# A change to a kernel

A Trainium2 kernel in Tile for eight cores. Each change is traced through the code before it is run; then its result is given, and at the end why.

## The inputs

From the reference program:

~~~python
D_MODEL = 1024
BATCH = 1
SEQ = 1024
DEPTH = 1
D_PLE = 256
RWKV_WIDTH = D_MODEL // 2
HEAD_SIZE = 64
N_HEADS = RWKV_WIDTH // HEAD_SIZE
POOL_WIDTH = D_MODEL - RWKV_WIDTH
POOL_WINDOWS = (2, 4, 8, 16)
N_POOL_GROUPS = len(POOL_WINDOWS)
POOL_GROUP = POOL_WIDTH // N_POOL_GROUPS
DECAY_LORA = 64
AAA_LORA = 64
GATE_LORA = 128
RWKV_SPLITS = (RWKV_WIDTH, 2 * RWKV_WIDTH, 3 * RWKV_WIDTH, 3 * RWKV_WIDTH + DECAY_LORA, 3 * RWKV_WIDTH + DECAY_LORA + AAA_LORA)
RWKV_IN = 3 * RWKV_WIDTH + DECAY_LORA + AAA_LORA + GATE_LORA
IN_WIDTH = RWKV_IN + POOL_WIDTH
D_FF = -(-8 * D_MODEL // (3 * 256)) * 256
ALPHA = (2.0 * DEPTH) ** 0.25
BETA = (8.0 * DEPTH) ** -0.25
LN_EPS = 1e-5
GN_EPS = 1e-5 * HEAD_SIZE
kernel_name = 'hybrid_rwkv7_pool_deepnorm'
~~~

The reference program's inputs, by name, type and shape, before any split over the cores:

~~~text
x: bfloat16 [1, 1024, 1024]
p: bfloat16 [1, 1, 1024, 256]
ln_in_g: bfloat16 [1024]
ln_in_b: bfloat16 [1024]
w_in: bfloat16 [1, 1024, 2304]
mu_shift: bfloat16 [1, 1792]
w0: bfloat16 [1, 512]
wl_up: bfloat16 [1, 64, 512]
a0: bfloat16 [1, 512]
al_up: bfloat16 [1, 64, 512]
gl_up: bfloat16 [1, 128, 512]
k_k: bfloat16 [1, 512]
k_a: bfloat16 [1, 512]
r_k: bfloat16 [1, 8, 64]
lnx_g: bfloat16 [1, 512]
lnx_b: bfloat16 [1, 512]
pool_w: bfloat16 [1, 4, 128, 128]
pool_scale: bfloat16 [1, 512]
w_out: bfloat16 [1, 1024, 1024]
ln1_g: bfloat16 [1, 1024]
ln1_b: bfloat16 [1, 1024]
ffn_gate: bfloat16 [1, 1024, 2816]
ffn_up: bfloat16 [1, 1024, 2816]
ffn_down: bfloat16 [1, 2816, 1024]
pl_proj: bfloat16 [1, 256, 1024]
pl_gate: bfloat16 [1, 1024, 1024]
ln2_g: bfloat16 [1, 1024]
ln2_b: bfloat16 [1, 1024]
~~~

## The kernel

This version passes the check below. Parts that the changes do not touch are left out, as marked.

~~~python
import ml_dtypes
import numpy as np
import concourse.bass as bass
from concourse import mybir
from concourse.kernels.custom_comms.mesh import tile_mesh_alltoall_device
from concourse.libnrt import PhysicalAddress, get_dma_mask_from_physical, logical_to_physical_core_id
from contextlib import ExitStack
AF = mybir.ActivationFunctionType
OP = mybir.AluOpType
BF = mybir.dt.bfloat16
F32 = mybir.dt.float32
ALL = ("core_a", "core_b", "hbm")
GROUPS = [list(range(8))]
CDEC = float(np.exp(-0.5))
ALPHA = float(2.0 ** 0.25)
LN_EPS = 1e-5
GN_EPS = 1e-5 * 64
NFF = 22
LEVELS = (2, 4, 8, 16, 32)
WIDE = ("ident", "rst", "up_s", "up_i", "cen", "ones")
HALF = ("id64", "us64", "u1", "l2", "l4", "l8", "l16", "l32")
KO = (0, 4, 1, 5, 2, 6, 3, 7)
# ... lines 23 to 43 left out
    def upper(b):
        return ((s // (2 * b)) == (t // (2 * b))) & ((t // b) % 2 == 1) & ((s // b) % 2 == 0)
# ... lines 46 to 71 left out
def kernel(tc, ins, outs):
    nc = tc.nc
    out = outs[0]
    V, A, G, PE, SP = nc.vector, nc.scalar, nc.gpsimd, nc.tensor, nc.sync
# ... lines 76 to 79 left out
    NT = tab.shape[1]
# ... lines 81 to 84 left out
    def cm(h, j):
        return (j // 2) * 4 + h * 2 + (j % 2)
    with ExitStack() as top:
# ... lines 88 to 92 left out
        masks = cp.tile([128, NT], BF, name="masks")
        wz = cp.tile([128, 512], BF, name="wz")
        V.memset(wz[:], 0.5)
        def warm(n, t):
            for _ in range(n):
                PE.matmul(t, lhsT=wz[:, 0:128], rhs=wz[:, 0:t.shape[-1]], start=True, stop=True)
        def mk(n):
            if n in WIDE:
                o = WIDE.index(n) * 128
                return masks[:, o:o + 128]
            o = len(WIDE) * 128 + HALF.index(n) * 64
            return masks[:, o:o + 64]
        ident = mk("ident")
        A.preload_act_table_set("natural_log_exp_and_others")
        xo = f1.tile([128, 1024], BF, name="xo")
        SP.dma_start(out=xo[:, 0:512], in_=ins["x"][0, :, 0:512])
        A.dma_start(out=xo[:, 512:1024], in_=ins["x"][0, :, 512:1024])
        vrA = f1.tile([18, 128], BF, name="vrA")
# ... lines 111 to 115 left out
        wsl = f1.tile([128, 8, 448], BF, name="wsl")
# ... lines 117 to 121 left out
        mub = f1.tile([128, 1, 64], BF, name="mub")
        for i_, o_ in ((0, 512),):
            SP.dma_start(out=mub[:, i_, :], in_=ins["mu_shift"][0:1, bass.ds(pid * 64 + o_, 64)].to_broadcast([128, 64]))
        wsh = f1.tile([128, 1, 8, 64], BF, name="wsh")
        vrB = f1.tile([10, 128], BF, name="vrB")
        vrC = fa.tile([20, 128], BF, name="vrC")
        def dup(r, n):
            return vrB[r:r + n, :].rearrange("j (h c) -> j h c", h=2)
        wal = cp.tile([128, 64], BF, name="wal")
# ... lines 131 to 142 left out
        glt = cp.tile([128, 64], BF, name="glt")
        lgx = cp.tile([128, 64], BF, name="lgx")
        lbx = cp.tile([128, 64], BF, name="lbx")
        bandt = cp.tile([128, 4, 128], BF, name="bandt")
        edget = cp.tile([128, 2, 4, 16], BF, name="edget")
        vecA = cp.tile([128, 18], F32, name="vecA")
        derl = cp.tile([128, 2], F32, name="derl")
        vec = cp.tile([128, 30], F32, name="vec")
        der = cp.tile([128, 16], F32, name="der")
        ybT = cp.tile([128, 4, 128], BF, name="ybT")
        ycat = cp.tile([128, 8, 64], BF, name="ycat")
        ysend = cp.tile([128, 8, 64], BF, name="ysend")
        pin = cp.tile([128, 256], BF, name="pin")
        plp = cp.tile([128, 2, 1024], BF, name="plp")
        hTo = cp.tile([128, 8, 130], BF, name="hTo")
        G.memset(hTo[:, :, 0:2], 0.0)
        hTa = cp.tile([128, 8, 128], BF, name="hTa")
        zs = cp.tile([128, 3, 2, 256], BF, name="zs")
        lgg = cp.tile([128, 8, 64], BF, name="lgg")
        bvg = cp.tile([128, 8, 64], BF, name="bvg")
        epsg = cp.tile([128, 1], F32, name="epsg")
        V.memset(epsg[:], GN_EPS)
        epsl = cp.tile([128, 1], F32, name="epsl")
        V.memset(epsl[:], LN_EPS)
        ln15 = cp.tile([128, 1], F32, name="ln15")
        V.memset(ln15[:], 15.0 * float(np.log(2.0)))
        rst = fa.tile([128, 4, 128], BF, name="rst")
        G.tensor_copy(out=rst[:], in_=mk("rst").unsqueeze(1).to_broadcast([128, 4, 128]))
        def ln_stats(halves, pool, tagp):
            st = pool.tile([128, 2, 6], F32, name=tagp + "st")
            mv = pool.tile([128, 2], F32, name=tagp + "mv")
            rs = pool.tile([128, 1], F32, name=tagp + "rs")
            nb = pool.tile([128, 1], F32, name=tagp + "nb")
            for q in range(2):
                V.bn_stats(out=st[:, q, :], in_=halves[q])
            V.bn_aggr(out=mv[:], in_=st[:])
            A.activation(rs[:], mv[:, 1:2], AF.Ln, bias=epsl[:])
            A.activation(rs[:], rs[:], AF.Exp, scale=-0.5)
            V.scalar_tensor_tensor(out=nb[:], in0=mv[:, 0:1], scalar=-1.0, in1=rs[:], op0=OP.mult, op1=OP.mult)
            return rs, nb
# ... lines 183 to 197 left out
        hTe = [f1.tile([128, 8, 4, 130], BF, name="hTe%d" % i) for i in range(2)]
        lsend = f1.tile([128, 2, 130], BF, name="lsend")
        lg = fa.tile([128, 8, 2, 130], BF, name="lg")
        pm = top.enter_context(tc.psum_pool(name="pm", bufs=1))
        def bank(shape, dt=F32, nm="b"):
            return pm.tile(shape, dt, name=nm, tag="ps", bufs=6)
        def bank2(shape, dt=F32, nm="c"):
            return pm.tile(shape, dt, name=nm, tag="psq", bufs=2)
        UN = {"k": (256, 8), "r": (320, 7), "v": (384, 9)}
        zp = {n: bank([128, 2, 256], F32, "z" + n) for n in UN}
        ACTE, PEE, DVEE = mybir.EngineType.Activation, mybir.EngineType.PE, mybir.EngineType.DVE
        zwarm = zp["v"][:].rearrange("p a b -> p (a b)")
        with tc.manual_schedule(engines={ACTE, PEE, DVEE}):
# ... lines 211 to 215 left out
            xh = f1.tile([128, 1024], BF, name="xh")
# ... lines 217 to 225 left out
            t1l = f1.tile([128, 2, 128], F32, name="t1l")
# ... lines 227 to 237 left out
            def vrows(r_, n_, o_):
                vps = bank2([128, 32], BF, "vps2")
                PE.transpose(vps[:, 0:n_], r_[:], ident[0:n_, 0:n_])
                V.tensor_copy(out=vec[:, o_:o_ + n_], in_=vps[:, 0:n_])
# ... lines 242 to 248 left out
        PLE = mybir.EngineType.Pool
        order = ExitStack()
        order.enter_context(tc.manual_schedule(engines={PLE}))
        wu = wp.tile([128, 8, 512], BF, name="wu", offset=16384 + 67584)
# ... lines 253 to 263 left out
        wout = wp.tile([128, 8, 1024], BF, name="wout", offset=0)
        gate = [wp.tile([128, 8, 1408], BF, name="gate%d" % i, offset=16384 + i * 22528) for i in range(2)]
        up = [wp.tile([128, 8, 1408], BF, name="up0", offset=16384 + 45056)]
        seed = hTe[1][0:1, 0, 0, 2:3]
        hTl = cp.tile([128, 8, 32], BF, name="hTl")
# ... lines 269 to 271 left out
        poolw = cp.tile([128, 4, 128], BF, name="poolw")
# ... lines 273 to 282 left out
        def halo(piece):
            V.tensor_copy(out=hTe[piece][:, 1:8, :, 1], in_=hTe[piece][:, 0:7, :, 129])
        def zmm(n, piece, which=(0, 1), ks=range(4)):
            col = UN[n][0]
            taps = 2 if n == "k" else 1
            for tap in which[:taps]:
                for k in ks:
                    kk_ = piece * 4 + k
                    lt = wsl[:, kk_, col:col + 64] if tap == 0 else wsh[:, 0, kk_, :]
                    for q in range(2):
                        for h in range(2):
                            c0 = q * 4 + h * 2
                            PE.matmul(zp[n][64 * h:64 * h + 64, q, :], lhsT=lt, rhs=hTe[piece][:, c0:c0 + 2, k, 2 - tap:130 - tap], start=(piece == 0 and tap == 0 and k == 0 and q == 0), stop=(piece == 1 and tap == taps - 1 and k == 3 and q == 1))
        E32 = ("thw", "cs", "nrm", "csm")
        def ta(shape, dt, nm):
            if nm in ("sq", "rn", "rk"):
                return fa.tile(shape, dt, name=nm, tag="e16", bufs=2)
            if nm in E32:
                return fa.tile(shape, dt, name=nm, tag="e32", bufs=4)
            return fa.tile(shape, dt, name=nm)
# ... lines 303 to 330 left out
        def c4(t):
            return t[:].rearrange("p (a b) -> p a b", a=4)
        t1s = {}
        t2s = {}
        def shift_a(n):
            vi = UN[n][1]
            ps = zp[n]
            t1s[n] = t1 = fa.tile([128, 2, 256], F32, name="t1", tag="t1", bufs=1)
            t2s[n] = t_ = fa.tile([128, 2, 256], BF, name="t2", tag="t2", bufs=1)
            G.memset(t_[0:64, 0, 0:1], 0.0)
            A.activation(t1[:], ps[:], AF.Identity, scale=der[:, vi:vi + 1])
        def shift_b(n):
            vi = UN[n][1]
            ps, t_ = zp[n], t2s[n]
            A.activation(t_[:, :, 1:256], ps[:, :, 0:255], AF.Identity, scale=vec[:, vi:vi + 1])
            A.activation(t_[64:128, :, 0], ps[0:64, :, 255], AF.Identity, scale=vec[0:64, vi:vi + 1])
            A.activation(t_[0:64, 1, 0:1], ps[64:128, 0, 255:256], AF.Identity, scale=vec[64:128, vi:vi + 1])
        def shift_g(n):
            u = list(UN).index(n)
            G.tensor_tensor(out=zs[:, u], in0=t1s[n][:], in1=t2s[n][:], op=OP.add)
        R2 = (slice(0, 64), slice(64, 128))
        def half(n, k):
            return mk(n).unsqueeze(1).to_broadcast([128, k, 64])
        LTd = ta([128, 8, 64], BF, "LTd")
        LTo = ta([64, 8, 64], BF, "LTo")
        U = fa.tile([128, 8, 64], BF, name="U", tag="U", bufs=2)
        M = fa.tile([128, 8, 64], BF, name="M", tag="M", bufs=2)
        bks = {}
        def bscores(jp):
            bks[jp] = bk = [bank([128, 2, 128]) for _ in range(2)]
            for m in range(2):
                for h in range(2):
                    j = jp * 2 + m
                    hs = R2[h]
                    PE.matmul(bk[h][0:64, m, 0:128], lhsT=bn[hs, j, 0:64], rhs=aq[hs, j, 0, :], start=True, stop=True)
                    PE.matmul(bk[h][64:128, m, 0:64], lhsT=bn[hs, j, 64:128], rhs=aq[hs, j, 0, 64:128], start=True, stop=True)
        def bevac(jp):
            gs = slice(jp * 4, jp * 4 + 4)
            for h in range(2):
                c0 = cm(h, jp * 2)
                V.tensor_tensor(out=LTd[:, c0:c0 + 2, :], in0=bks[jp][h][:, :, 0:64], in1=half("us64", 2), op=OP.mult)
            V.tensor_tensor(out=LTd[:, gs, :], in0=LTd[:, gs, :], in1=half("id64", 4), op=OP.add)
            V.tensor_tensor(out=U[:, gs, :], in0=LTd[:, gs, :], in1=half("u1", 4), op=OP.mult)
            ps = bank2([128, 4, 64])
            for i in range(4):
                for r in R2:
                    PE.matmul(ps[r, i, :], lhsT=U[r, jp * 4 + i, :], rhs=mk("id64")[r, :], start=True, stop=True)
            A.copy(M[:, gs, :], ps[:])
        uT = cp.tile([128, 2, 512], BF, name="uT")
        ups = {}
        def umm(ks):
            if 0 in ks:
                ups[0] = bank2([128, 512], F32, "ups")
            for k in ks:
                PE.matmul(ups[0][:], lhsT=hTo[:, k, 2:130], rhs=wu[:, k, :], start=(k == 0), stop=(k == 7))
        def uhalo():
            ups[1] = bank([128, 512], F32, "uph")
            for a in range(2):
                for j in range(4):
                    PE.matmul(ups[1][32 * j:32 * j + 32, :], lhsT=hTl[:, 2 * j + a, :], rhs=wu[:, 2 * j + a, :], start=(a == 0), stop=(a == 1), tile_position=(0, 32 * j))
        with tc.manual_schedule(engines={ACTE, PEE, DVEE}):
# ... lines 392 to 437 left out
            QS = (slice(0, 256), slice(256, 512))
# ... lines 439 to 469 left out
        def bc_load(nm, pool, **kw):
            t = pool.tile([128, 1024], BF, name="bc_" + nm, **kw)
            if nm.startswith("ln1"):
                G.tensor_copy(out=t[0:1, 0:1], in_=ycat[0:1, 0, 0:1])
            SP.dma_start(out=t[:], in_=ins[nm][0].unsqueeze(0).to_broadcast([128, 1024]))
            bc[nm] = t
        gv = ins["ffn_gate"][0].rearrange("(k p) c -> p k c", p=128)
        uv = ins["ffn_up"][0].rearrange("(k p) c -> p k c", p=128)
        def w_load(wt, src, q):
            SP.dma_start(out=wt[q // 2][:, :, (q % 2) * 704:(q % 2) * 704 + 704], in_=src[:, :, q * 704:q * 704 + 704])
        def w_part(wt, src, lo, hi, k0=0, k1=8):
            SP.dma_start(out=wt[1][:, k0:k1, lo:hi], in_=src[:, k0:k1, 1408 + lo:1408 + hi])
# ... lines 482 to 497 left out
        def t2(shape, dt, nm):
            return f2.tile(shape, dt, name=nm)
# ... lines 500 to 510 left out
        PT = t2([128, 8, 64], BF, "PT")
# ... lines 512 to 519 left out
        dF = fa.tile([64, 8, 64], F32, name="dF", tag="e32", bufs=4)
        G.tensor_tensor(out=dF[:], in0=ident[0:64, 0:64].unsqueeze(1).to_broadcast([64, 8, 64]), in1=f64[:].unsqueeze(2).to_broadcast([64, 8, 64]), op=OP.mult)
        def level(M, U, b, f1_, f2_, f3_, fpe):
            last = b == 32
            X = fa.tile([128, 8, 64], BF, name="X", tag="X", bufs=2)
            M2 = fa.tile([128, 8, 64], BF, name="M2", tag="M", bufs=2)
            U2 = U6 if last else fa.tile([128, 8, 64], BF, name="U2", tag="U", bufs=2)
# ... lines 527 to 559 left out
        def none():
            pass
        kb = {}
        def kscores(jp, h):
            kb[jp, h] = bk = bank2([128, 2, 256])
            for m in range(2):
                j = jp * 2 + m
                PE.matmul(bk[:, m, :], lhsT=kt[R2[h], j, :], rhs=aq[R2[h], j, :, :].rearrange("p a b -> p (a b)"), start=True, stop=True)
        def amask(jp, h):
            c0 = cm(h, jp * 2)
            V.tensor_tensor(out=AkT[:, c0:c0 + 2, :], in0=kb[jp, h][:, :, 0:128], in1=up_s.to_broadcast([128, 2, 128]), op=OP.mult)
        def qmask(jp, h):
            c0 = cm(h, jp * 2)
            A.copy(QkT[:, c0:c0 + 2, :], kb[jp, h][:, :, 128:256])
            G.tensor_tensor(out=QkT[:, c0:c0 + 2, :], in0=QkT[:, c0:c0 + 2, :], in1=up_i.to_broadcast([128, 2, 128]), op=OP.mult)
        qb = {}
        def qscores(jp, h):
            qb[jp, h] = bk = bank2([128, 2, 128])
            for m in range(2):
                j = jp * 2 + m
                PE.matmul(bk[:, m, :], lhsT=bn[R2[h], j, :], rhs=aq[R2[h], j, 1, :], start=True, stop=True)
        def bmask(jp, h):
            c0 = cm(h, jp * 2)
            V.tensor_tensor(out=QbT[:, c0:c0 + 2, :], in0=qb[jp, h][:], in1=up_i.to_broadcast([128, 2, 128]), op=OP.mult)
        def totok(src, dst, cen=False, late=False):
            ps = bank([128, 4, 128], F32 if cen else BF, "tk")
            for j in range(4):
                if cen:
                    PE.matmul(ps[:, j, :], lhsT=src[:, j, :], rhs=mk("cen"), start=True, stop=True)
                else:
                    PE.transpose(ps[:, j, :], src[:, j, :], ident)
            def evac(q, cpy=A.copy):
                cpy(dst[:, q * 4:q * 4 + 4, :].rearrange("p (h m) c -> p m h c", h=2), ps[:, 2 * q:2 * q + 2, :].rearrange("p m (h c) -> p m h c", h=2))
            if late:
                return evac
            for q in range(2):
                evac(q)
        vz4 = vz.rearrange("p (a b) -> p a b", a=4)
        def gatep():
            psg = bank([128, 8, 64])
            for c in range(8):
                PE.matmul(psg[:, c, :], lhsT=sgd[:, c, :], rhs=glt[:], start=True, stop=True)
            A.copy(gtok[:], psg[:])
        def bonus():
            for h in range(2):
                psb = bank([128, 8])
                for j in range(4):
                    c = cm(h, j)
                    PE.matmul(psb[:, c:c + 1], lhsT=rk[R2[h], j * 128:(j + 1) * 128], rhs=ones[R2[h], :], start=True, stop=True)
                A.copy(bon[:].rearrange("p (q h m) -> p q h m", q=2, h=2)[:, :, h], psb[:].rearrange("p (q h m) -> p q h m", q=2, h=2)[:, :, h])
        order.enter_context(tc.manual_schedule(engines={ACTE, PEE, DVEE}))
        yex = ExitStack()
        ycc = yex.enter_context(tc.collective(replica_groups=GROUPS, shared_outs=[ycat[:]], sems=1))
        if True:
            def vshift():
                shift_b("v")
                shift_g("v")
            M, U = level(M, U, 2, none, none, lambda: (umm(range(6, 8)), shift_a("v"), A.copy(uT[:, 0, :], ups[0][:]), V.scalar_tensor_tensor(out=rk[:], in0=rz, scalar=vec[:, 6:7], in1=k2[:], op0=OP.mult, op1=OP.mult)), lambda: (vrows(vrC, 20, 10), totok(aq[:, :, 0, :], ga[:, :, 1, :])))
            G.tensor_copy(out=bandt[:, :, 0:16], in_=edget[:, 0])
            for j in range(4):
                G.tensor_scalar(out=bh[:, j, :], in0=bn[:, j, :], scalar1=ff[:, j:j + 1], scalar2=None, op0=OP.mult)
            M, U = level(M, U, 4, lambda: V.tensor_copy(out=uT[:, 1, :], in_=ups[1][:]), lambda: amask(0, 0), lambda: (qmask(0, 0), vshift()), lambda: (uhalo(), kscores(0, 0)))
            for j in range(4):
                G.tensor_scalar(out=kh[:, j, :], in0=kt[:, j, :], scalar1=ff[:, j:j + 1], scalar2=None, op0=OP.mult)
            G.memset(PT[64:128], 0.0)
            G.memset(QhT[64:128], 0.0)
            M, U = level(M, U, 8, lambda: bmask(0, 0), lambda: amask(0, 1), lambda: (qmask(0, 1), gatep()), lambda: (kscores(0, 1), qscores(0, 0)))
            M, U = level(M, U, 16, lambda: bmask(0, 1), lambda: amask(1, 0), lambda: (qmask(1, 0), totok(vz4, vcen[:], True)), lambda: (kscores(1, 0), qscores(0, 1)))
            M, U = level(M, U, 32, lambda: bmask(1, 0), none, none, lambda: (kscores(1, 1), qscores(1, 0)))
            G.tensor_tensor(out=lgg[:], in0=gtok[:], in1=lgx[:].unsqueeze(1).to_broadcast([128, 8, 64]), op=OP.mult)
            dT = t2([128, 4, 128], BF, "dT")
            def pool_band():
                psd = bank([128, 4, 128], F32, "psd")
                for g in range(4):
                    PE.matmul(psd[:, g, :], lhsT=uT[:, 0, g * 128:g * 128 + 128], rhs=bandt[:, g, :], start=(g == 0), stop=False)
                for g in range(4):
                    PE.matmul(psd[:, g, 0:16], lhsT=uT[:, 1, g * 128:g * 128 + 128], rhs=edget[:, 1, g, :], start=False, stop=(g == 3))
                return psd
            cols = ((0, 512), (512, 768), (768, 1024))
            def hmix(n):
                lo, hi = cols[n]
                mix.append((bank if n < 2 else bank2)([128, hi - lo], F32, "mixp"))
                for k in range(lo // 128, hi // 128):
                    PE.matmul(mix[n][:, k * 128 - lo:k * 128 - lo + 128], lhsT=hTa[:, k, :], rhs=ident, start=(k * 128 == lo), stop=False)
            mix = []
            X = fa.tile([128, 8, 64], BF, name="X6", tag="X", bufs=2)
            psX = [bank([128, 4, 64]) for _ in range(2)]
            for g in range(2):
                for i in range(4):
                    PE.matmul(psX[g][64:128, i, :], lhsT=LTo[:, g * 4 + i, :], rhs=M[0:64, g * 4 + i, :], start=True, stop=True)
            V.tensor_copy(out=X[64:128, 0:4, :], in_=psX[0][64:128])
            A.copy(X[64:128, 4:8, :], psX[1][64:128])
            bonus()
            amask(1, 1)
            qmask(1, 1)
            psU = []
            for g in range(2):
                psU.append(bank([128, 4, 64]))
                for i in range(4):
                    c = g * 4 + i
                    PE.matmul(psU[g][0:64, i, :], lhsT=X[64:128, c, :], rhs=U[64:128, c, 64:128], start=True, stop=True)
                if g == 0:
                    eb = totok(bh[:], btok[:], late=True)
            psA = []
            for g in range(2):
                psA.append(bank([128, 4, 64]))
                for i in range(4):
                    c = g * 4 + i
                    PE.matmul(psA[g][:, i, :], lhsT=AkT[:, c, :], rhs=vcen[:, c, :], start=True, stop=True)
            V.tensor_copy(out=U[0:64, 0:4, 64:128], in_=psU[0][0:64])
            A.copy(U[0:64, 4:8, 64:128], psU[1][0:64])
            V.tensor_copy(out=ga[:, 0:4, 0, :], in_=psA[0][:])
            A.copy(ga[:, 4:8, 0, :], psA[1][:])
            eb(0)
            eb(1)
            ek_ = totok(kh[:], ktok[:], late=True)
            vev = totok(vz4, vtok[:], late=True)
            for q in range(2):
                vev(q, lambda o, i: V.tensor_copy(out=o, in_=i))
            ua = t2([128, 8, 2, 64], BF, "ua")
            for g in range(2):
                ps = bank([128, 4, 128])
                for i in range(4):
                    c = g * 4 + i
                    PE.matmul(ps[:, i, :], lhsT=U[:, c, :], rhs=ga[:, c].rearrange("p a b -> p (a b)"), start=True, stop=True)
                if g == 1:
                    ek_(0)
                    ek_(1)
                (V.tensor_copy if g == 0 else A.copy)(ua[:, g * 4:g * 4 + 4].rearrange("p c a b -> p c (a b)"), ps[:])
            qscores(1, 1)
            bmask(1, 1)
            psd = pool_band()
            def pmap(g):
                gs = slice(max(g * 4, 1), g * 4 + 4)
                psp = bank([64, 4, 64])
                for c in range(gs.start, gs.stop):
                    PE.matmul(psp[:, c - g * 4, :], lhsT=ua[:, c, 1, :], rhs=btok[:, c, :], start=True, stop=True)
                V.tensor_tensor(out=PT[0:64, gs], in0=psp[:, gs.start - g * 4:4], in1=dF[:, gs], op=OP.add)
            def qhat(cs_):
                ps = bank([64, 4, 128], F32, "qh")
                for i, c in enumerate(cs_):
                    h, j = (c % 4) // 2, (c // 4) * 2 + c % 2
                    PE.matmul(ps[:, i, :], lhsT=ua[:, c, 1, :], rhs=QbT[:, c, :], start=True, stop=False)
                    PE.matmul(ps[:, i, :], lhsT=ident[:, R2[h]], rhs=aq[:, j, 1, :], start=False, stop=True)
                A.copy(QhT[0:64, cs_.start:cs_.stop, :], ps[:, 0:len(cs_), :])
            ssq = t2([128, 8], F32, "ssq")
            ysq = fa.tile([128, 8, 64], F32, name="ysq", tag="e32", bufs=4)
            yc = fa.tile([128, 8, 64], BF, name="yc", tag="e16", bufs=2)
            psos = {}
            def gn_square(lo, hi):
                if hi - lo == 1:
                    A.activation(ysq[:, lo], psos[lo][:, 0], AF.Square, accum_out=ssq[:, lo:hi])
                else:
                    A.activation(ysq[:, lo:hi], psos[lo][:], AF.Square)
            def gn_sum(lo, hi):
                V.tensor_reduce(out=ssq[:, lo:hi], in_=ysq[:, lo:hi], axis=mybir.AxisListType.X, op=OP.add)
            def gn_rs(lo, hi):
                A.activation(ssq[:, lo:hi], ssq[:, lo:hi], AF.Ln, bias=epsg[:], scale=1.0 / 64)
                A.activation(ssq[:, lo:hi], ssq[:, lo:hi], AF.Exp, scale=-0.5)
            def gn_gain(lo, hi):
                V.tensor_tensor(out=yc[:, lo:hi], in0=psos[lo][:], in1=lgg[:, lo:hi], op=OP.mult)
            def gn_out(e, lo, hi, between=None):
                e.tensor_tensor(out=yc[:, lo:hi], in0=yc[:, lo:hi], in1=ssq[:, lo:hi].unsqueeze(2).to_broadcast([128, hi - lo, 64]), op=OP.mult)
                if between:
                    between()
                e.tensor_tensor(out=ysend[:, lo:hi], in0=yc[:, lo:hi], in1=bvg[:, lo:hi], op=OP.add)
            Ss = {}
            psq = {}
            def base(c):
                if c < 7:
                    psq[c] = bank2([128, 64], F32, "psq")
                    PE.matmul(psq[c][:], lhsT=ktok[:, c:c + 2, :].rearrange("p a b -> p (a b)"), rhs=vcen[:, c, :], start=True, stop=False)
                    PE.matmul(psq[c][:], lhsT=btok[:, c:c + 2, :].rearrange("p a b -> p (a b)"), rhs=ua[:, c, 0, :], start=False, stop=(c == 0))
            def state(c):
                Ss[c] = Sn = f2.tile([128, 64], BF, name="S", tag="S", bufs=7)
                if c:
                    PE.matmul(psq[c][:], lhsT=PT[:, c:c + 2, :].rearrange("p a b -> p (a b)"), rhs=Ss[c - 1][:], start=False, stop=True)
                V.tensor_copy(out=Sn[:], in_=psq[c][:])
                if c:
                    base(c + 1)
            def opart(lo, hi):
                pso = bank([128, hi - lo, 64], F32, "pso")
                psos[lo] = pso
                for c in range(lo, hi):
                    PE.matmul(pso[:, c - lo, :], lhsT=QkT[:, c, :], rhs=vcen[:, c, :], start=(c == lo), stop=False)
                    PE.matmul(pso[:, c - lo, :], lhsT=QbT[:, c, :], rhs=ua[:, c, 0, :], start=False, stop=False)
            def spart(c, lo, hi):
                PE.matmul(psos[lo][:, c - lo, :], lhsT=QhT[:, c, :], rhs=Ss[c - 1][:], start=False, stop=(c == hi - 1))
            def ymix(k):
                for n, (lo, hi) in enumerate(cols):
                    PE.matmul(mix[n][:], lhsT=ybT[:, k, :], rhs=wout[:, 4 + k, lo:hi], start=False, stop=False)
            G.tensor_tensor(out=bvg[:], in0=vtok[:], in1=bon[:].unsqueeze(2).to_broadcast([128, 8, 64]), op=OP.mult)
            G.tensor_tensor(out=bvg[:], in0=bvg[:], in1=lbx[:].unsqueeze(1).to_broadcast([128, 8, 64]), op=OP.add)
            G.tensor_tensor(out=bvg[:], in0=bvg[:], in1=gtok[:], op=OP.mult)
            base(0)
            state(0)
            pmap(0)
            base(1)
            hmix(0)
            A.copy(dT[:], psd[:])
            state(1)
            pmap(1)
            state(2)
            qhat(range(1, 4))
            hmix(1)
            state(3)
            psy = bank([128, 4, 128], F32, "psy")
            for g in range(4):
                PE.matmul(psy[:, g, :], lhsT=poolw[:, g, :], rhs=dT[:, g, :], start=True, stop=True)
            def yb(gs):
                for g in gs:
                    A.activation(ybT[:, g, :], psy[:, g, :], AF.Identity, scale=vec[:, 10 + g:11 + g])
            opart(0, 4)
            for c in range(1, 4):
                spart(c, 0, 4)
            yb(range(2))
            gn_square(0, 4)
            state(4)
            qhat(range(4, 6))
            state(5)
            gn_sum(0, 4)
            yb(range(2, 4))
            qhat(range(6, 8))
            gn_rs(0, 4)
            state(6)
            gn_gain(0, 4)
            opart(4, 6)
            spart(4, 4, 6)
            spart(5, 4, 6)
            opart(6, 7)
            spart(6, 6, 7)
            gn_square(4, 6)
            gn_sum(4, 6)
            gn_square(6, 7)
            gn_out(G, 0, 4)
            opart(7, 8)
            spart(7, 7, 8)
            hmix(2)
            ymix(0)
            ymix(1)
            pps = bank2([128, 2, 128], BF, "ppT")
            for k in range(2):
                PE.transpose(pps[:, k, :], pin[:, k * 128:(k + 1) * 128], ident)
            pT = cp.tile([128, 2, 128], BF, name="pT")
            ymix(2)
            ymix(3)
            gn_gain(4, 6)
            gn_gain(6, 7)
            gn_square(7, 8)
            gn_gain(7, 8)
            gn_rs(4, 8)
            up.append(wp.tile([128, 8, 1408], BF, name="up1", offset=16384 + 67584))
            gn_out(V, 4, 8, lambda: G.tensor_copy(out=up[1][0:1, 0, 0:1], in_=yc[0:1, 4, 0:1]))
            A.copy(pT[:], pps[:])
            pqs = []
            def pproj(n):
                pqs.append(bank2([128, 512], F32, "ppp"))
                warm(2 * n, pqs[n][:])
                for k in range(2):
                    PE.matmul(pqs[n][:], lhsT=pT[:, k, :], rhs=plp[:, k, n * 512:n * 512 + 512], start=(k == 0), stop=(k == 1))
            pp = cp.tile([128, 1024], BF, name="pp")
            pproj(0)
            A.copy(pp[:, 0:512], pqs[0][:])
            yinc = ycc.remote_dma_broadcast_einops(ycat[:], ysend[:], remote_sem=ycc.sems[0], rearrange="R P S F -> S P R F")
            fbs.close()
            fas.close()
            for o_ in (512, 960):
                G.tensor_copy(out=up[1][0:1, 0, o_:o_ + 1], in_=ysend[0:1, 0, 0:1])
            G.tensor_copy(out=gate[1][0:1, 2, 0:1], in_=ysend[0:1, 0, 0:1])
            for o_ in (256, 1024):
                G.tensor_copy(out=gate[1][0:1, 0, o_:o_ + 1], in_=ysend[0:1, 0, 0:1])
            ycc.wait_inc(ycc.sems[0], yinc, acquire=[ycat[:]])
            yex.close()
        with tc.sbuf_pool(name="back", bufs=1, reuse_waits="tile") as bp:
            w_part(up, uv, 0, 512)
            w_part(gate, gv, 0, 256, 2, 8)
            for glo, ghi, lo, hi in ((256, 1024, 512, 960), (1024, 1408, 960, 1408)):
                w_part(gate, gv, glo, ghi)
                w_part(up, uv, lo, hi)
            down = bp.tile([128, NFF, 1024], BF, name="down")
            if True:
                yps = [bank([128, 2, 128], BF, "yps") for _ in range(2)]
                yaT = bp.tile([128, 4, 128], BF, name="yaT")
                for k in range(4):
                    PE.transpose(yps[k // 2][:, k % 2, :], ycat[:, 2 * k:2 * k + 2, :].rearrange("p a b -> p (a b)"), ident)
                V.tensor_copy(out=yaT[:, 0:2], in_=yps[0][:])
                A.copy(yaT[:, 2:4], yps[1][:])
                for n, (lo, hi) in enumerate(cols):
                    for k in range(4):
                        PE.matmul(mix[n][:], lhsT=yaT[:, k, :], rhs=wout[:, k, lo:hi], start=False, stop=(k == 3))
                bc_load("ln1_g", bp)
                bc_load("ln1_b", bp)
                plg = wp.tile([128, 8, 1024], BF, name="plg", offset=0)
                SP.dma_start(out=plg[:], in_=ins["pl_gate"][0].rearrange("(k p) c -> p k c", p=128))
                x1 = bp.tile([128, 1024], BF, name="x1", tag="x1", bufs=1)
                st1 = bp.tile([128, 3, 6], F32, name="st1")
                mv1 = bp.tile([128, 2], F32, name="mv1")
                rs1 = bp.tile([128, 1], F32, name="rs1")
                nb1 = bp.tile([128, 1], F32, name="nb1")
                for n in range(3):
                    V.bn_stats(out=st1[:, n, :], in_=mix[n][:])
                V.bn_aggr(out=mv1[:], in_=st1[:])
                A.activation(rs1[:], mv1[:, 1:2], AF.Ln, bias=epsl[:])
                A.activation(rs1[:], rs1[:], AF.Exp, scale=-0.5)
                V.scalar_tensor_tensor(out=nb1[:], in0=mv1[:, 0:1], scalar=-1.0, in1=rs1[:], op0=OP.mult, op1=OP.mult)
                for lo, hi in ((0, 256), (256, 512)):
                    V.tensor_scalar(out=x1[:, lo:hi], in0=mix[0][:, lo:hi], scalar1=mv1[:, 0:1], scalar2=rs1[:], op0=OP.subtract, op1=OP.mult)
                    A.activation(x1[:, 512 + lo:512 + hi], mix[1][:, lo:hi] if lo < 256 else mix[2][:], AF.Identity, bias=nb1[:], scale=rs1[:])
                G.tensor_copy(out=down[0:1, 0, :].rearrange("p (q c) -> p q c", q=2)[:, :, 0], in_=x1[0:1, 0:2])
                for f, c in ((11, 0), (11, 512), (17, 512), (20, 512)):
                    G.tensor_copy(out=down[0:1, f, c:c + 1], in_=x1[0:1, 0:1])
                dv = ins["ffn_down"][0].rearrange("(k p) c -> p k c", p=128)
                cuts = ((0, 512), (512, 896), (896, 1024))
                for f0, f1_ in ((0, 11), (11, 22)):
                    SP.dma_start(out=down[:, f0:f1_, 0:512], in_=dv[:, f0:f1_, 0:512])
                for f0, f1_ in ((0, 11), (11, 17), (17, 20), (20, 22)):
                    SP.dma_start(out=down[:, f0:f1_, 512:1024], in_=dv[:, f0:f1_, 512:1024])
                h1T = bp.tile([128, 8, 128], BF, name="h1T")
                pproj(1)
                transpose_affine(x1, h1T, vec, 14, 22, KO, (0, 1, 2, 3))
                A.copy(pp[:, 512:1024], pqs[1][:])
                hb = bp.tile([128, 1024], BF, name="hb")
                G.tensor_tensor(out=hb[:], in0=x1[:], in1=bc["ln1_g"][:], op=OP.mult)
                G.tensor_tensor(out=hb[:], in0=hb[:], in1=bc["ln1_b"][:], op=OP.add)
                fT = bp.tile([128, NFF, 128], BF, name="fT")
                for b in range(6):
                    nb_ = min(4, NFF - 4 * b)
                    pg = bank([128, nb_, 128], F32, "pg")
                    pu = bank([128, nb_, 128], F32, "pu")
                    for wt, ps in ((gate, pg), (up, pu)):
                        first = b == 0 and wt is gate
                        for i, k in [(i, k) for k in KO for i in range(nb_)] if first else [(i, k) for i in range(nb_) for k in range(8)]:
                            f = 4 * b + i
                            PE.matmul(ps[:, i, :], lhsT=wt[f // 11][:, k, (f % 11) * 128:(f % 11) * 128 + 128], rhs=h1T[:, k, :], start=(i == 0 and k == 0) if first else (k == 0), stop=(i == nb_ - 1 and k == KO[-1]) if first else (k == 7))
                    sl = bp.tile([128, 4, 128], BF, name="sl", tag="sl", bufs=2)
                    A.activation(sl[:, 0:nb_, :], pg[:], AF.Silu)
                    V.tensor_tensor(out=fT[:, 4 * b:4 * b + nb_, :], in0=sl[:, 0:nb_, :], in1=pu[:], op=OP.mult)
                ee = bp.tile([128, 1024], F32, name="ee", tag="ee", bufs=1)
                for n in range(2):
                    ns = slice(n * 512, n * 512 + 512)
                    ps = bank([128, 512], F32, "plps")
                    for k in range(8):
                        PE.matmul(ps[:], lhsT=h1T[:, k, :], rhs=plg[:, k, ns], start=(k == 0), stop=(k == 7))
                    A.activation(ee[:, ns], ps[:], AF.Tanh, scale=0.5)
                    V.tensor_scalar(out=ee[:, ns], in0=ee[:, ns], scalar1=0.5, scalar2=0.5, op0=OP.mult, op1=OP.add)
                    V.tensor_tensor(out=ee[:, ns], in0=ee[:, ns], in1=pp[:, ns], op=OP.mult)
                    V.scalar_tensor_tensor(out=ee[:, ns], in0=hb[:, ns], scalar=ALPHA, in1=ee[:, ns], op0=OP.mult, op1=OP.add)
                clo = cuts[2][0]
                eeb = bp.tile([128, 1024 - clo], BF, name="eeb")
                V.tensor_copy(out=eeb[:], in_=ee[:, clo:1024])
                bc_load("ln2_g", wp, offset=16384 + 16384)
                bc_load("ln2_b", wp, offset=16384 + 16384 + 2048)
                A.preload_act_table_set("natural_log_exp_and_others")
                outs_ = ((0, 256), (256, 512), (512, 768), (768, 1024))
                h2 = bp.tile([128, 1024], F32, name="h2")
                st = bp.tile([128, 3, 6], F32, name="l2st")
                mv = bp.tile([128, 2], F32, name="l2mv")
                rs = bp.tile([128, 1], F32, name="l2rs")
                nb = bp.tile([128, 1], F32, name="l2nb")
                for n, (lo, hi) in enumerate(cuts):
                    ps = bank2([128, hi - lo], F32, "dps")
                    if n == 2:
                        PE.matmul(ps[:], lhsT=ident, rhs=eeb[:], start=True, stop=False)
                    for f in range(NFF):
                        PE.matmul(ps[:], lhsT=fT[:, f, :], rhs=down[:, f, lo:hi], start=(f == 0 and n < 2), stop=(f == NFF - 1))
                    if n < 2:
                        V.tensor_tensor(out=h2[:, lo:hi], in0=ps[:], in1=ee[:, lo:hi], op=OP.add)
                    V.bn_stats(out=st[:, n, :], in_=h2[:, lo:hi] if n < 2 else ps[:])
                V.bn_aggr(out=mv[:], in_=st[:])
                A.activation(rs[:], mv[:, 1:2], AF.Ln, bias=epsl[:])
                A.activation(rs[:], rs[:], AF.Exp, scale=-0.5)
                ob = [wp.tile([128, hi - lo], BF, name="ob%d" % lo, offset=16384 + 16384 + 4096 + 2 * lo) for lo, hi in outs_]
                every = [wp.tile([128, 8, hi - lo], BF, name="every%d" % lo, offset=16384 + 16 * lo) for lo, hi in outs_]
                xh2 = bp.tile([128, 1024], BF, name="xh2", tag="x1", bufs=1)
                V.scalar_tensor_tensor(out=h2[:, 0:256], in0=h2[:, 0:256], scalar=mv[:, 0:1], in1=bc["ln2_g"][:, 0:256], op0=OP.subtract, op1=OP.mult)
                V.scalar_tensor_tensor(out=nb[:], in0=mv[:, 0:1], scalar=-1.0, in1=rs[:], op0=OP.mult, op1=OP.mult)
                V.scalar_tensor_tensor(out=ob[0][:], in0=h2[:, 0:256], scalar=rs[:], in1=bc["ln2_b"][:, 0:256], op0=OP.mult, op1=OP.add)
                for lo, hi in ((256, 512), (512, 768), (768, clo), (clo, 1024)):
                    A.activation(xh2[:, lo:hi], ps[:] if lo == clo else h2[:, lo:hi], AF.Identity, bias=nb[:], scale=rs[:])
                for n in range(1, 4):
                    lo, hi = outs_[n]
                    V.tensor_tensor(out=xh2[:, lo:hi], in0=xh2[:, lo:hi], in1=bc["ln2_g"][:, lo:hi], op=OP.mult)
                    V.tensor_tensor(out=ob[n][:], in0=xh2[:, lo:hi], in1=bc["ln2_b"][:, lo:hi], op=OP.add)
            order.close()
            with tc.collective(replica_groups=GROUPS, shared_outs=[e[:] for e in every], sems=2 * len(outs_)) as cc:
                for arm in tc.SwitchCoreId([PLE, mybir.EngineType.SP, ACTE], n=128):
                    rank = arm.logical % 8
                    phys = [logical_to_physical_core_id(arm.logical - rank + r, arm.node_id_4) for r in range(8)]
                    masks = [get_dma_mask_from_physical(phys[r], phys[0]) for r in range(8)]
                    if rank:
                        pa = PhysicalAddress.from_phys(phys[0], node_id=arm.node_id_4)
                        for n in range(len(outs_)):
                            cc.remote_dma(every[n][:, rank, :], ob[n][:], remote_sem=cc.sems[2 * n + rank // 4], pid=pa.pnc, routing_id=pa.rid, dma_engine_mask=masks[rank])
                    else:
                        cc.wait_entry_barrier(synchronizes=[e[:] for e in every])
                        sides = (range(1, 4), range(4, 8))
                        incs = [sum(masks[r].bit_count() for r in side) for side in sides]
                        def put(n, side):
                            lo, hi = outs_[n]
                            if side < 0:
                                A.dma_start(out=out[0, 0:128, lo:hi], in_=ob[n][:])
                                return
                            rs_ = sides[side]
                            here = every[n][:, rs_.start:rs_.stop, :]
                            cc.wait_inc(cc.sems[2 * n + side], incs[side], acquire=[here])
                            SP.dma_start(out=out[0, rs_.start * 128:rs_.stop * 128, lo:hi].rearrange("(r p) f -> p r f", p=128), in_=here)
                        for n, side in ((0, -1), (1, -1), (2, -1), (3, -1), (0, 0), (0, 1), (1, 0), (1, 1), (2, 0), (2, 1), (3, 0), (3, 1)):
                            put(n, side)
~~~

## The check

Each version is built for the chip and then run in the instruction-level simulator with its race detector on. The run must end, and the outputs must be finite and agree with the reference within bounds. A version can fail by a data race, a semaphore race, a deadlock, NaN or inf, wrong values, a read of memory that it has not written, or a refusal by the build. The simulator fills memory that was never written with NaN and refuses most reads of bytes that still belong to an earlier tile. Tile gives a tile its slot at its first write; tiles of one tag take their slots in the order in which the code first writes them, while other ready work may be reordered; a deadlock over slots is found when the kernel is built.

## Change 1, to the kernel above

~~~diff
--- before.py
+++ after.py
@@ -778,7 +778,7 @@
             qhat(range(4, 6))
             state(5)
             gn_sum(0, 4)
-            yb(range(2, 4))
+            yb(range(2, 3))
             qhat(range(6, 8))
             gn_rs(0, 4)
             state(6)
@@ -808,6 +808,7 @@
             gn_square(7, 8)
             gn_gain(7, 8)
             gn_rs(4, 8)
+            yb(range(3, 4))
             up.append(wp.tile([128, 8, 1408], BF, name="up1", offset=16384 + 67584))
             gn_out(V, 4, 8, lambda: G.tensor_copy(out=up[1][0:1, 0, 0:1], in_=yc[0:1, 4, 0:1]))
             A.copy(pT[:], pps[:])
~~~

### Trace

1. The diff, hunk by hunk.
   - Hunk 1: `yb(range(2, 4))` becomes `yb(range(2, 3))`. This removes one ScalarE activation at that point, which read `psy[:, 3, :]` (tag "ps") and `vec[:, 13:14]` and wrote `ybT[:, 3, :]`.
   - Hunk 2: `yb(range(3, 4))` is added after `gn_rs(4, 8)` and before the `up1` tile. It has the same operands; no shape, semaphore or tag changes.

2. Hunk 1, writers of `ybT`. The tile is `cp.tile([128, 4, 128], BF, name="ybT")`. Its only printed writer is `A.activation(ybT[:, g, :], psy[:, g, :], AF.Identity, scale=vec[:, 10 + g:11 + g])`. The first call, `yb(range(2))`, writes g = 0 and 1, columns 0..255. The second call now writes g = 2, columns 256..383. Columns 384..511 stay unwritten until the new call.

3. Readers of `ybT`. `ymix(k)` issues three matmuls, one per entry of `cols`, with `lhsT=ybT[:, k, :]` and `rhs=wout[:, 4 + k, lo:hi]`, into mix[0] (512 wide), mix[1] (256) and mix[2] (256). The trips:
   - `ymix(0)` reads columns 0..127, written by the first call.
   - `ymix(2)` reads columns 256..383, written by the shortened second call.
   - `ymix(3)` reads columns 384..511.
   
   In code order `ymix(3)` stands just before `gn_gain(4, 6)`; then come `gn_gain(6, 7)`, `gn_square(7, 8)`, `gn_gain(7, 8)`, `gn_rs(4, 8)`, and only then `yb(range(3, 4))`.

4. Could the later write still reach the earlier read? The block runs under `manual_schedule` for ScalarE, TensorE and VectorE. Dependencies follow traced accesses in code order: a read traced before a write gives a write-after-read edge, so the activation must follow the matmul. Nothing makes the matmul wait for a write traced later. Orders are therefore consistent: no race and no cycle, but `ymix(3)` reads before the data exists.

5. Hunk 2, slots of tag "ps" (bufs=6): does the longer life of `psy` starve an allocation? After `psy`, the code first writes `pso` 0..4, `qh` 4..6, `qh` 6..8, then `pso` at 4, 6 and 7.
   - Each `qh` is emptied by its own `A.copy` into QhT.
   - `psos[0]` is last read by `gn_gain(0, 4)`, before `opart(4, 6)` in the code.
   - At `opart(7, 8)` the live tiles are mix[0], mix[1], `psy`, pso4, pso6 and pso7, which is six of six.
   
   The older `psd` left at `A.copy(dT[:], psd[:])`. The first later request on the tag is `yps`, after `yb(range(3, 4))` and the gains. The slots suffice, so no deadlock follows.

6. Tag "psq" (bufs=2): mix[2] and `pps` hold both slots, and `pproj(0)` needs `pps` released by `A.copy(pT[:], pps[:])`. That copy follows the new activation on ScalarE, whose inputs `psy` and `vec` are ready and whose write-after-read edge waits on `ymix(3)`. TensorE reaches `ymix(3)` before `pproj(0)`. The chain ends.

7. Legality of the moved activation: PSUM source, fp32 per-partition scale, bf16 SBUF output, as for g = 2. `vec[:, 13:14]` is filled by `vrows(vrC, 20, 10)` in the first level call. The move adds no operand the engine cannot take.

8. What does `ymix(3)` fetch? `ybT` already has its slot from the write of g = 0, so the tile exists; columns 384..511 within it have no write. The pool `cp` is created in lines left out, so whether other bytes ever lay there cannot be shown. Nothing printed writes them, and `cp` tiles live to the end of the kernel. The simulator therefore supplies NaN as stationary data.

9. Where the NaN goes. `lhsT=ybT[:, 3, :]` spans all 128 contraction rows, so every product sum is NaN in all columns of mix[0], mix[1] and mix[2]. The accumulation uses start=False and stop=False, so the later `yaT` matmuls add onto NaN. `V.bn_stats(out=st1[:, n, :], in_=mix[n][:])` then makes the mean and variance NaN, and `x1`, `h1T`, `h2` and `ob` follow.

10. Weighing. Slots, legality and engine order hold. The one fault is certain on every schedule: `ymix(3)` consumes the last quarter of `ybT` before its only writer. Because the tile is allocated and the bytes are merely unwritten, the forecast is NaN on the way to the output. A report worded as a read of unwritten memory is the second possibility.

Verdict before the run: it produces NaN or inf (chance of passing: 3 in 100).

### Result

The version read memory that it had not written, or went out of bounds.

~~~text
concourse.bass_interp.WorkerFailure: Worker process crashed during simulation: 1 (exit code 1), 2 (exit code 1), 3 (exit code 1), 4 (exit code 1), 5 (exit code 1), 6 (exit code 1), 7 (exit code 1), 8 (exit code 1)
Worker 1 raised RuntimeError: Attempt to read data for sbuf tensor ybT_156 (id: 25) accessed memory that's uninitialized
(The other workers' errors are in this exception's `raised`, and on stderr.)
~~~

## Trying a fix

Steps 3 and 8 found this fault: the unwritten `ybT` of the message is columns 384..511, which `ymix(3)` reads before `yb(range(3, 4))`. Only the outcome's label differs. The read must follow the write; moving `ymix(3)` down keeps the activation as late as the change wants it.

~~~diff
--- before.py
+++ after.py
@@ -803,5 +803,4 @@
             pT = cp.tile([128, 2, 128], BF, name="pT")
             ymix(2)
-            ymix(3)
             gn_gain(4, 6)
             gn_gain(6, 7)
@@ -810,4 +809,5 @@
             gn_rs(4, 8)
             yb(range(3, 4))
+            ymix(3)
             up.append(wp.tile([128, 8, 1408], BF, name="up1", offset=16384 + 67584))
             gn_out(V, 4, 8, lambda: G.tensor_copy(out=up[1][0:1, 0, 0:1], in_=yc[0:1, 4, 0:1]))
~~~

All four quarters of `ybT` are now written before their `ymix` reads. The matmuls still precede the `yaT` matmuls that close the sums, and `pproj(0)`, whose slot is freed by `A.copy(pT[:], pps[:])`; that copy waits for no later matmul. The risk is tag "ps", with six of six slots live at `opart(7, 8)` while `psy` is held. No seventh is requested before the new activation, so a pass is likely. Chance of passing: 93 in 100.

The patched version passed the check.

The run confirms that the patched version passes; it was not run on a chip. The patch cures the fault and keeps the late activation. It puts the read behind the write in place of the write behind the read. `ymix(3)` now comes after ScalarE's `gn_square(7, 8)` and `gn_rs(4, 8)`. `pproj(0)` already came after them, because it reads `pT`, which `A.copy(pT[:], pps[:])` writes behind them on ScalarE. The pass shows no slot deadlock but does not print the six-of-six count.

## Why change 1 failed

The rule comes from the code, and the message bears it out: a read traced before the only write of its bytes does not wait for that write, and the simulator stopped at this one, a matmul's `lhsT`.

Before the change, `yb(range(2, 4))` stood ahead of every `ymix` call, so each slice was written before its matmuls in code order.

A chip would be harmed by the same order: `ymix(3)` would multiply whatever SBUF held there into all three `mix` sums, without an error being required. Not run on a chip.

The trace in hindsight. Steps 3, 4 and 8 decided it, and the cause was right; the form of the failure was not.

Step 8 is false in "supplies NaN as stationary data": the simulator raised an uninitialized-read error at that read. Step 10 is false in "the forecast is NaN on the way to the output", and ranked a read of unwritten memory second; that read is what was reported. Step 9's NaN sums and its chain through `bn_stats` were not reached.

Step 8's doubt over the unseen pool `cp` is settled: the bytes counted as uninitialized. A slot deadlock is found when the kernel is built, and change 1 was built and reached the simulator, so the conclusion of steps 5 and 6, that it causes none, holds. The patched version keeps the longer life of `psy` and passed as well; the counts themselves are not printed.

To carry over. When a loop of writes to one tile is split and its last trip moved down, find the reader of that trip's slice and check that it still comes after the moved write in code order.
